# A change to a kernel

A Trainium2 kernel in raw Bass. Each change is traced through the code before it is run; then its result is given, and at the end why.

## The inputs

From the reference program:

~~~python
D_MODEL = 1024
BATCH = 1
SEQ = 256
DEPTH = 2
D_MIX = D_MODEL
D_POOL = D_MIX // 2
POOL_WINDOWS = (2, 4, 8, 16)
N_POOL_GROUPS = len(POOL_WINDOWS)
POOL_GROUP_DIM = D_POOL // N_POOL_GROUPS
D_ATTN = D_MIX - D_POOL
NA_HEAD_DIM = 32
NA_HEADS = D_ATTN // NA_HEAD_DIM
D_IN = D_POOL + 3 * D_ATTN
GRID_W = 64
NA_KH_MAX = 8
NA_KW = 16
D_FF = 4 * D_MODEL
N_EXPERTS = 8
TOP_K = 2
D_FF_EXPERT = (7 * D_MODEL) // 2
MOE_BLOCK = 256
RMS_EPS = 1e-6
N_DENSE = (DEPTH + 1) // 2
N_MOE = DEPTH // 2
kernel_name = 'hybrid_pool_natten_moe_encoder'
_drawn_inputs = setup_inputs
def setup_inputs(seed: int = 0) -> dict:
    key = jax.random.key(seed)
    ks = jax.random.split(key, 17)
    f32 = jnp.float32
    def nrm(k, shape, scale):
        return jax.random.normal(k, shape, f32) * scale
    def gain(k, shape):
        return 1.0 + 0.05 * jax.random.normal(k, shape, f32)
    return {
        'x': nrm(ks[0], (BATCH, SEQ, D_MODEL), 1.0),
        'mix_norm_pre': gain(ks[1], (DEPTH, D_MODEL)),
        'mix_norm_post': gain(ks[2], (DEPTH, D_MODEL)),
        'ffn_norm_pre': gain(ks[3], (DEPTH, D_MODEL)),
        'ffn_norm_post': gain(ks[4], (DEPTH, D_MODEL)),
        'w_in': nrm(ks[5], (DEPTH, D_MODEL, D_IN), D_MODEL ** -0.5),
        'pool_w': nrm(ks[6], (DEPTH, N_POOL_GROUPS, POOL_GROUP_DIM, POOL_GROUP_DIM), POOL_GROUP_DIM ** -0.5),
        'pool_scale': gain(ks[7], (DEPTH, D_POOL)),
        'na_rpb': nrm(ks[8], (DEPTH, NA_HEADS, 2 * NA_KH_MAX - 1, 2 * NA_KW - 1), 0.1),
        'w_out': nrm(ks[9], (DEPTH, D_MIX, D_MODEL), D_MIX ** -0.5),
        'dense_w_gate': nrm(ks[10], (N_DENSE, D_MODEL, D_FF), D_MODEL ** -0.5),
        'dense_w_up': nrm(ks[11], (N_DENSE, D_MODEL, D_FF), D_MODEL ** -0.5),
        'dense_w_down': nrm(ks[12], (N_DENSE, D_FF, D_MODEL), D_FF ** -0.5),
        'moe_router': nrm(ks[13], (N_MOE, D_MODEL, N_EXPERTS), D_MODEL ** -0.5),
        'moe_w_gate': nrm(ks[14], (N_MOE, N_EXPERTS, D_MODEL, D_FF_EXPERT), D_MODEL ** -0.5),
        'moe_w_up': nrm(ks[15], (N_MOE, N_EXPERTS, D_MODEL, D_FF_EXPERT), D_MODEL ** -0.5),
        'moe_w_down': nrm(ks[16], (N_MOE, N_EXPERTS, D_FF_EXPERT, D_MODEL), D_FF_EXPERT ** -0.5),
    }
def setup_inputs(seed=0):
    import zlib
    import numpy as np
    out = dict(_drawn_inputs(seed))
    spreads = {}
    factors = {}
    for name, (base, spread) in spreads.items():
        noise = np.random.default_rng([zlib.crc32(name.encode()), seed]).standard_normal(out[name].shape)
        drawn = base * np.exp(spread * noise) if base else spread * noise
        out[name] = __import__('jax').numpy.asarray(drawn.astype(out[name].dtype))
    for name, factor in factors.items():
        out[name] = (out[name] * factor).astype(out[name].dtype)
    return out
~~~

## The kernel

This version passes the check below. Parts that the changes do not touch are left out, as marked.

~~~python
from contextlib import ExitStack
import concourse.bass as bass
from concourse import mybir
from concourse.alu_op_type import AluOpType as ALU
ACT = mybir.ActivationFunctionType
AX = mybir.AxisListType
F32 = mybir.dt.float32
F32R = mybir.dt.float32r
I32 = mybir.dt.int32
P = 128
D = 1024
DT = D // P
S = 256
NT = S // P
DEPTH = 2
C4 = 512
C2 = 256
HEADS = 16
HD = 32
ROWS, COLS = 4, 64
QC = 32
WIN = 40
# ... lines 23 to 29 stand in the diff
FE = 3584
DBLOCKS = 4096 // C4
NE = 8
CAP = 96
# ... lines 34 to 38 left out
FH = FE // 2
FJ = FH // 4
DJ = D // 4
# ... lines 42 to 45 left out
RING = 3
STAGE = 3
MIX_LOADS = 6
DENSE_LOADS = 3 * DBLOCKS
# ... lines 50 to 56 stand in the diff
    for b in range(1, blocks):
        order += [("gate", b), ("down", b - 1), ("up", b)]
    return order + [("down", blocks - 1)]
DENSE = ffn_order(DBLOCKS)
UNITS = 3 * DT
EXTRA_TURNS = UNITS // EXTRA_SLOTS
HALF_UNITS = DT // 2
BANKS = 2 * TG
PARTS = BANKS - 1
assert UNITS % EXTRA_SLOTS == 0 and HALF_UNITS * UNIT == FT * D
# ... lines 67 to 69 left out
K_EDGE = K_MASK + 2 * WIN
# ... lines 71 to 75 left out
K_ZERO = K_CAP + NE
K_EPS = K_ZERO + 2
# ... lines 78 to 81 left out
def hybrid_encoder(nc, x, mix_pre, mix_post, ffn_pre, ffn_post, w_in, pool_w, pool_scale, rpb,
                   w_out, d_gate, d_up, d_down, router, e_gate, e_up, e_down, consts, out):
    with ExitStack() as ctx:
        def sem(name):
            return ctx.enter_context(nc.semaphore(name))
        plan_top = [-(-nc.sbuf_base // 32) * 32]
        def sb(name, shape, dt=F32, over=None, skip=0):
            size = 4
            for n in shape[1:]:
                size *= n
            if over is None:
                at = plan_top[0]
                plan_top[0] += -(-size // 32) * 32
            else:
                at = addr[over] + skip
            addr[name] = at
            return nc.alloc_sbuf_tensor_at(name, shape, dt, offset=at)
        addr = {}
        bias = sb("bias", [P, HEADS * 2 * ROWS * WIN])
        qT = sb("qT", [P, 4, S])
        kT = sb("kT", [P, 4, S])
        vv = sb("vv", [P, NT, C4])
        win_a = sb("win_a", [P, S + 2 * POOL_PAD])
        win_b = sb("win_b", [P, S + 2 * POOL_PAD])
        ring = sb("ring", [P, RING, 8 * C4])
        w_hi = sb("w_hi", [P, STAGE, 8 * C2], F32R)
        w_lo = sb("w_lo", [P, STAGE, 8 * C2], F32R)
# ... lines 109 to 119 stand in the diff
        cols = sb("cols", [P, 8])
        st = sb("st", [P, 64])
        prob = sb("prob", [P, 2, 4, ROWS, COLS])
        poolw = sb("poolw", [P, 4, P])
        ypT_lo = sb("ypT_lo", [P, 4, S], F32R)
# ... lines 125 to 130 left out
        item_gate = sb("item_gate", [P, NT, ITEMS + 1])
        cur = sb("cur", [P, 3, NT])
        plan = sb("plan", [1, 8], I32)
# ... lines 134 to 144 stand in the diff
        hT_full = sb("hT_full", [P, DT, S], over="hT_hi")
        lgT = sb("lgT", [P, S], over="poolw", skip=4 * (DT * CAP + TG * DJ))
        ypT_hi = sb("ypT_hi", [P, 4, S], F32R, over="hT_hi")
        yaT_hi = sb("yaT_hi", [P, 4, S], F32R, over="hT_lo")
        yaT_lo = sb("yaT_lo", [P, 4, S], F32R, over="hT_lo", skip=4 * 4 * S)
        dhid_hi = sb("dhid_hi", [P, 4, S], F32R, over="qT")
        dhid_lo = sb("dhid_lo", [P, 4, S], F32R, over="kT")
        dsilu = sb("dsilu", [P, 2, C4], over="vv")
        facc = sb("facc", [P, NT, D], over="prob")
        hid = sb("hid", [P, 2, TG, FJ], over="hT_hi")
        e = hid[:, :, :, :].rearrange("p h s (t r) -> p h s t r", r=Q)
        hidp = sb("hidp", [P, 2, FT, Q], over="hT_hi", skip=4 * 2 * TG * FJ)
        xT = sb("xT", [P, TG, DT, Q], over="poolw")
        y = sb("y", [P, TG, DJ], over="poolw", skip=4 * DT * CAP)
        pickw = sb("pickw", [P, NT, TG * P], over="poolw", skip=4 * (DT * CAP + TG * DJ))
        pick = sb("pick", [P, NT, CAP], over="poolw", skip=4 * (DT * CAP + TG * DJ + NT * TG * P))
        spread = sb("spread", [P, NT, TG, P], over="gpre")
        units = [sb(f"unit{k}", [P, UNIT], over="bias", skip=4 * UNIT * k) for k in range(SLOTS)]
# ... lines 163 to 173 left out
        before = cst[:, K_LT:K_LT + 64].rearrange("p (e f) -> p e f", e=NE)
# ... lines 175 to 191 left out
        def columns_half(ap, c):
            return ap.rearrange("p (t n) -> p t n", t=DT)[:, :, c * C2:(c + 1) * C2]
        def halves(seq, rows_first):
            out_ = []
            for c in range(2):
                n = 2 * seq + c
                src = ring[:, seq % RING, :]
                hi, lo = w_hi[:, n % STAGE, :], w_lo[:, n % STAGE, :]
                if rows_first:
                    out_.append((src[:, c * 8 * C2:(c + 1) * 8 * C2], hi, lo))
                else:
                    out_.append((columns_half(src, c), hi.rearrange("p (t n) -> p t n", t=DT),
                                 lo.rearrange("p (t n) -> p t n", t=DT)))
            return out_
        def rows_first(seq):
            j = seq % (MIX_LOADS + DENSE_LOADS)
# ... lines 208 to 214 stand in the diff
        hi_ready = sem("hi_ready")
        split_ready = sem("split_ready")
        half_done = sem("half_done")
        cst_landed = sem("cst_landed")
# ... lines 219 to 224 stand in the diff
        rwords_landed = [[sem(f"rwords_landed{layer}_{i}") for i in range(4)] for layer in range(DEPTH)]
        bias_part = sem("bias_part")
        cols_tp = sem("cols_tp")
        cols_ready = sem("cols_ready")
        squares = sem("squares")
        rms_pre = sem("rms_pre")
        hs_ready = sem("hs_ready")
        hs_tp = sem("hs_tp")
        hT_hi_ready = sem("hT_hi_ready")
        hT_ready = sem("hT_ready")
# ... lines 235 to 259 left out
        h_ready = sem("h_ready")
# ... lines 261 to 288 left out
        product_done = sem("product_done")
        e_ready = sem("e_ready")
        y_act = sem("y_act")
# ... lines 292 to 308 stand in the diff
            for k in range(g + 1):
                n -= 1 << k
                dst = bufs[k % 2]
                link(eng.tensor_tensor(dst[:, 0:n], src[:, 0:n], src[:, (1 << k):(1 << k) + n], ALU.add))
                src = dst
            at = POOL_PAD - w // 2
            mean = src[:, at:at + S]
            link(eng.tensor_scalar(mean, mean, 1.0 / w, None, ALU.mult))
            ends = bass.AP(src, mean.offset, [list(mean.ap[0]), [S - 8, 2], [1, 8]])
            link(eng.tensor_tensor(ends, ends, edge[:, g], ALU.mult))
            return eng.tensor_tensor(delta[:, g, :], mean, uT[:, g, POOL_PAD:POOL_PAD + S], ALU.subtract)
        MH = 2 * MOE0
        def quad(j):
            return slice(Q * j, Q * (j + 1))
        def bank(half, s):
            return (pa, pb, pc)[s][:, half * C4:half * C4 + FJ]
# ... lines 325 to 334 left out
        def unit_loads(i, u):
            if isinstance(i, int):
                return (i * UNITS + u) // SLOTS + 1
            slot = u % EXTRA_SLOTS
            return (i - NE) * EXTRA_TURNS + (-(-(NE * UNITS - slot) // SLOTS) + u // EXTRA_SLOTS + 1)
# ... lines 340 to 342 left out
        down_out = (pd[:, 0:DJ], pd[:, C4:C4 + DJ], pd[:, DJ:2 * DJ])
        comb_out = (pb[:, 0:C4], pb[:, C4:2 * C4], pc[:, 0:C4], pc[:, C4:2 * C4])
        last_out = (pc[:, 0:C4], pc[:, C4:2 * C4], pd[:, 0:C4], pd[:, C4:2 * C4])
        end_out = ((pa[:, 0:DJ], pa[:, C4:C4 + DJ], pb[:, 0:DJ], pb[:, C4:C4 + DJ]),
                   (pc[:, 0:DJ], pc[:, C4:C4 + DJ], pd[:, 0:DJ], pd[:, C4:C4 + DJ]))
        def by_bank(ap):
            return ap.rearrange("p (b n) -> p b n", b=4)
        total = [psum[:, 4 * C4 * t:4 * C4 * (t + 1)].rearrange("p (b n) -> p b n", b=4)[:, :, 0:DJ] for t in range(NT)]
        block = ctx.enter_context(nc.Block())
        @block.sync
# ... lines 353 to 365 stand in the diff
            for layer in range(DEPTH):
                s0 = mixing_first_load(layer)
# ... lines 368 to 376 stand in the diff
                    for j, (what, b) in enumerate(DENSE):
                        cut = slice(b * C4, (b + 1) * C4)
                        if what == "down":
# ... lines 380 to 383 left out
            def load_unit(i, expert, u):
                part, v = u // DT, u % DT
                if part == 2:
                    src = e_down[0, expert].rearrange("e (h p t) n -> p (e h) (t n)", h=2, p=P)
                    at = v % HALF_UNITS * UNIT
                    src = src[:, v // HALF_UNITS, at:at + UNIT]
                else:
                    src = (e_gate, e_up)[part][0, expert].rearrange("e (t p) n -> p (e t) n", p=P)[:, v, :]
                slot = unit_slot(i, u)
                sp.dma_start(units[slot][:, :], src).then_inc(unit_landed[slot], 16)
            zeroth = slice(0, 1)
            sp.wait_ge(scored, GROUPS * DEPTH)
            load_unit(0, zeroth, 0)
            sp.wait_ge(delta_dve_ready, DEPTH)
            load_unit(0, zeroth, 1)
            sp.wait_ge(pv_done, GROUPS * DEPTH)
            sp.wait_ge(delta_ready, 3 * DEPTH)
            for u in range(2, 5):
                sp.wait_ge(split_ready, 2 * (MOE0 - 4 + u))
                load_unit(0, zeroth, u)
            for u in range(5, 9):
                sp.wait_ge(half_done, MH - max(7 - u, 0))
# ... lines 406 to 411 stand in the diff
            sp.wait_ge(order_ready, 1)
            for i in range(1, NE):
                expert = bass.ds(sp.value_load(order[0:1, i:i + 1], min_val=0, max_val=NE - 1), 1)
# ... lines 415 to 420 stand in the diff
                with sp.If(n < extra):
                    expert = bass.ds(sp.value_load(plan[0:1, bass.ds(n, 1)], min_val=0, max_val=NE - 1), 1)
                    for u in range(UNITS):
                        sp.wait_ge(unit_done, (n + NE) * UNITS + max(u - EXTRA_SLOTS + 1, 0))
                        load_unit(n + NE, expert, u)
            for t in range(NT):
                sp.wait_ge(h_ready, 2 * 3 + t + 1)
                sp.dma_start(out[0, t * P:(t + 1) * P, :], h[:, t, :]).then_inc(out_landed, 16)
            sp.wait_ge(out_landed, 16 * NT)
        @block.gpsimd
        def _(pool):
            steps = [0]
            def link(ins):
                steps[0] += 1
                ins.then_inc(pool_step, 1)
# ... lines 436 to 443 stand in the diff
                if n:
                    pool.wait_ge(h_ready, 2 * n)
                pool.dma_start(gpost[:, :], src.partition_broadcast(P)).then_inc(gpost_landed, 16)
            def build_bias(layer):
                for quarter in range(4):
                    pool.wait_ge(rwords_landed[layer][quarter], 64)
# ... lines 450 to 456 stand in the diff
                    if layer and quarter < 2:
                        load_rwords(pool, layer, quarter + 2)
            def window_means(layer):
# ... lines 460 to 465 left out
            def plan_items():
# ... lines 467 to 501 left out
                for src, mine, dst in ((pos, item_slot, item_pos), (gates, item_gates, item_gate)):
# ... lines 503 to 505 left out
                    pool.tensor_copy(dst[:, :, 1:NE], te(mine)[:, :, 1:NE]).then_inc(items_ready, 1)
# ... lines 507 to 527 left out
                for n in range(EXTRA):
                    for src, dst in ((slots, item_pos), (item_gates, item_gate)):
                        link(pool.tensor_scalar(own, item, float(n + 1), None, ALU.is_equal))
                        link(pool.tensor_tensor(own, own, src, ALU.mult))
                        sum_last(dst[:, :, NE + n:NE + n + 1], te(own), NE)
# ... lines 533 to 539 left out
                    compare(tmp8, numbers, row[:, n:n + 1].broadcast_to([P, NE]), ALU.is_equal)
                    link(pool.tensor_tensor(tmp8, tmp8, item_expert, ALU.mult))
                    sum_last(row[:, n:n + 1], tmp8, NE)
                link(pool.tensor_copy(row[:, 7:8], inc[:, 7:8]))
# ... lines 544 to 566 stand in the diff
                    load_rwords(pool, 1, 1)
                    build_bias(1)
                    load_gpost(2)
                    load_gpre(3)
# ... lines 571 to 573 left out
        def _(pe):
            mm = pe.matmul
            def product(dst, still, moving, start, stop):
                mm(dst, still[0], moving[0], start=start, stop=False)
                mm(dst, still[0], moving[1], start=False, stop=False)
                return mm(dst, still[1], moving[0], start=False, stop=stop)
# ... lines 580 to 582 left out
            def open_half(n, dsts, half):
                w = [a.rearrange("p (t n) -> p t n", t=DT) for a in (w_hi[:, half % STAGE, :], w_lo[:, half % STAGE, :])]
                pe.wait_ge(hT_hi_ready, 4 * n + 4)
                pe.wait_ge(hi_ready, half + 1)
                for kind, (k, tok) in enumerate(((0, hT_hi), (0, hT_lo), (1, hT_hi))):
                    if kind == 2:
                        pe.wait_ge(split_ready, half + 1)
                    for f in range(2):
                        for dt in range(DT):
                            if kind == 1 and f == 0 and dt % 4 == 0:
                                pe.wait_ge(hT_ready, 4 * n + 3 + dt // 4)
# ... lines 594 to 596 left out
            def transposes(n):
                for t in range(NT):
                    bank = (pc, pd)[t]
                    for dt in range(DT):
                        if dt == 0 and n:
                            pe.wait_ge(hs_half, 2 * (n - 1) + t + 1)
                        elif dt == (4 if n else 0):
                            pe.wait_ge(hs_ready, 2 * n + t + 1)
# ... lines 605 to 612 stand in the diff
                    if part == 0 and f >= 2:
                        pe.wait_ge((fill_act, fill_dve)[f % 2], 4 * layer + f // 2)
# ... lines 615 to 622 stand in the diff
                            moving = [w[:, dt, :] for w in parts]
                        else:
                            still = [w[:, dt, part * P:(part + 1) * P] for w in parts]
                            moving = tok
                        ins = product(dst, still, moving, dt == 0, dt == DT - 1)
                    if part == 1:
                        ins.then_inc(half_done, 1)
                def scores(g):
# ... lines 631 to 636 left out
                    for mi in range(2):
                        for ri in range(2):
# ... lines 639 to 642 left out
                            at = ri * C4 + mi * C2
# ... lines 644 to 706 left out
                            if (j, half) != (0, 2):
                                ins.then_inc(half_done if j else bank_done, 1)
                if layer == 0:
# ... lines 710 to 716 stand in the diff
                    fill(f, 1)
                pe.wait_ge(cols_ready, 1)
                for g in range(GROUPS):
# ... lines 720 to 725 left out
                    elif g == 5:
                        values(1)
                    elif g == 7:
# ... lines 729 to 734 left out
                pe.wait_ge(poolw_landed, 16 * (layer + 1))
# ... lines 736 to 792 left out
            def routing():
                pe.wait_ge(router_landed, 16)
                pe.wait_ge(hT_hi_ready, 4 * 3 + 2)
                for half in range(2):
                    if half:
                        pe.wait_ge(hT_ready, 4 * 3 + 2)
# ... lines 799 to 863 left out
            def expert_item(i, groups, before, after, first=False, last=False, extra=False):
                def landed(u):
                    pe.wait_ge(unit_landed[unit_slot(i, u)], unit_loads(i, u) * 16)
                def project_tokens(dt, u, half, s):
                    w = units[unit_slot(i, u)]
                    for j in range(4):
                        at = half * FH + j * FJ
# ... lines 871 to 873 left out
                def project_hidden(half, u, tiles, s):
                    for t in tiles:
                        for j in range(4):
                            at = t * D + j * DJ
# ... lines 878 to 886 left out
                for dt in range(DT):
# ... lines 888 to 895 left out
                    ins.then_inc(unit_done, 1)
# ... lines 897 to 901 left out
                for dt in range(DT):
# ... lines 903 to 911 left out
                    ins.then_inc(unit_done, 1)
                if not first:
                    pe.wait_ge(y_act, i)
                for v in range(0, DT, 2):
# ... lines 916 to 934 left out
                    ins.then_inc(unit_done, 1)
# ... lines 936 to 940 left out
                    ins.then_inc(unit_done, 1)
                if last or extra:
                    combine_end(i, groups)
            pe.wait_ge(cst_landed, 16)
# ... lines 945 to 952 left out
            for i in range(NE):
                g = [ITEM_CAP[n] // Q for n in (max(i - 1, 0), i)] + [ITEM_CAP[i + 1] // Q if i + 1 < NE else TG]
                expert_item(i, g[1], g[0], g[2], first=i == 0, last=i == NE - 1)
# ... lines 956 to 960 left out
        def _(act):
            counts = {"split": 0, "squares": 0}
            def split_to(n):
# ... lines 964 to 991 stand in the diff
                act.activation(dst, (pc, pd)[t][:, k * C4:(k + 1) * C4].rearrange("p (a n) -> p a n", a=4),
                               ACT.Copy).then_inc(hT_hi_ready, 1)
            def square(dst, src, c):
                counts["squares"] += 1
                act.activation(dst, src, ACT.Square, accum_out=st[:, c:c + 1]).then_inc(squares, 1)
            def root_of_sums(c):
                act.wait_ge(squares, counts["squares"])
                return act.activation(st[:, c:c + 1], st[:, c:c + 1], ACT.Sqrt, scale=1.0 / D,
                                      bias=st[:, 16 + c:17 + c])
            def norm_pair(n, value):
                act.preload_act_table(ACT.Sqrt)
                if n == 1:
                    act.wait_ge(bias_part, 8 * DEPTH)
                for t in range(NT):
# ... lines 1006 to 1016 left out
                    for j in range(2):
                        act.wait_ge((h_half, h_ready)[j], 2 * n + t + 1)
                        square((junk if n == 2 else pt23)[:, t, j * C4:(j + 1) * C4], h[:, t, j * C4:(j + 1) * C4], pre + 16 * (1 - j))
                    act.wait_ge(sum_ready, 4 * n + 2 * t + 2)
                    root_of_sums(pre).then_inc(rms_pre, 1)
# ... lines 1022 to 1024 left out
            def last_norm(value):
                act.preload_act_table(ACT.Sqrt)
                for t in range(NT):
                    act.wait_ge(comb_done, value + t)
                    rms(by_bank(pt23[:, t, :]), total[t], 14 + t).then_inc(rms_post, 1)
            def mixing(layer):
                h0 = 2 * mixing_first_load(layer)
                def fill_q():
                    act.wait_ge(half_done, h0 + 1)
                    for m in range(2):
                        dst = qT[:, m, :].rearrange("p (b r c) -> p r b c", b=2, r=ROWS)
                        ins = act.activation(dst, query_order(pc[:, m * S:(m + 1) * S]), ACT.Copy, scale=HD ** -0.5)
                    ins.then_inc(fill_act, 1)
                def fill(f, dst):
                    act.wait_ge(half_done, h0 + f + 1)
                    act.activation(dst, pc[:, 0:C4].rearrange("p (a n) -> p a n", a=2), ACT.Copy).then_inc(fill_act, 1)
                def exps(g):
                    b = g // 4
                    act.wait_ge(negmax_ready, GROUPS * layer + g + 1)
                    for m in range(4):
                        p = prob[:, g % 2, m, :, WIN0 * b:WIN0 * b + WIN]
                        ins = act.activation(p, p, ACT.Exp, bias=negmax[:, g % 2, m:m + 1],
                                             accum_out=sums[:, g % 2, m:m + 1])
                    ins.then_inc(exp_done, 1)
                def probs_out(g):
# ... lines 1050 to 1052 left out
                    act.activation(pt(g % 4)[:, 1], pb[:, C4:2 * C4].rearrange("p (m q) -> p m q", m=4),
                                   ACT.Copy).then_inc(pt_act, 1)
                def heads(part, pairs):
                    act.wait_ge(pv_done, GROUPS * layer + pairs)
                    hi, _, src = heads_out(part)
                    act.activation(hi, src, ACT.Copy).then_inc(yaT_hi_ready, 1)
# ... lines 1059 to 1090 left out
            def dense():
                h0 = 2 * MIX_LOADS
                for j, (what, b) in enumerate(DENSE):
                    for c in range(2):
# ... lines 1095 to 1097 left out
                        if what == "gate":
# ... lines 1099 to 1101 left out
                            act.activation(dsilu[:, c, :], pc[:, c * C4:(c + 1) * C4], ACT.Silu).then_inc(
                                dsilu_ready, 1)
                        elif what == "up":
                            act.wait_ge(dprod_ready, 2 * b + c + 1)
                            act.activation(dhid_hi[:, 2 * c:2 * c + 2, :],
                                           dsilu[:, c, :].rearrange("p (f n) -> p f n", f=2), ACT.Copy).then_inc(
                                dhid_hi_ready, 1)
            def spread_in(i, groups, bank, combined_before):
# ... lines 1110 to 1112 left out
                act.activation(spread[:, :, 0:groups, :], bank[:, :].rearrange("p (t s n) -> p t s n", t=NT, n=P)[
                    :, :, 0:groups, :], ACT.Copy).then_inc(spread_ready, 1)
            def expert_item(i, groups, first=False, last=False, extra=False):
                if last:
                    spread_in(i, groups, pc, i)
                for half in range(2):
                    for s in range(groups):
                        if (half, s) == (1, groups - 1):
                            act.wait_ge(unit_done, i * UNITS + DT)
# ... lines 1122 to 1125 left out
                if not last:
                    spread_in(i, groups, pa, None if first else ends(i) - 1 if extra else i)
                act.wait_ge(unit_done, i * UNITS + UNITS)
                both = pd[:, :].rearrange("p (b n) -> p b n", b=2)[:, :, 0:DJ]
                ins = act.activation(y[:, 0:2, :], both, ACT.Copy)
                if groups == TG:
# ... lines 1132 to 1138 stand in the diff
            act.preload_act_table(ACT.Silu)
            dense()
            norm_pair(1, 2 * (MIX_LOADS + DENSE_LOADS))
# ... lines 1142 to 1146 left out
            for i in range(NE):
                expert_item(i, ITEM_CAP[i] // Q, first=i == 0, last=i == NE - 1)
# ... lines 1149 to 1155 left out
        def _(dve):
            counts = {"step": 0, "split": 0}
            def link(ins):
                counts["step"] += 1
                ins.then_inc(dve_step, 1)
                dve.wait_ge(dve_step, counts["step"])
            def split_to(n):
                while counts["split"] < n:
                    k = counts["split"]
                    dve.wait_ge(hi_ready, k + 1)
                    src, hi, lo = halves(k // 2, rows_first(k // 2))[k % 2]
                    dve.tensor_tensor(lo, src, hi.bitcast(F32), ALU.subtract).then_inc(split_ready, 1)
                    counts["split"] += 1
# ... lines 1169 to 1183 stand in the diff
                if n == 3:
                    dve.wait_ge(hs_tp, 4 * n + 2 * t + k + 1)
                    dve.tensor_copy(hT_full[part], src).then_inc(hT_ready, 1)
                    return
                dve.wait_ge(hT_hi_ready, 4 * n + 2 * t + k + 1)
                dve.tensor_tensor(hT_lo[part], src, hT_hi[part].bitcast(F32), ALU.subtract).then_inc(hT_ready, 1)
            def residual_part(t, j, c):
                cut = slice(j * C4, (j + 1) * C4)
                return dve.scalar_tensor_tensor(out=h[:, t, cut], in0=hs[:, t, cut], scalar=st[:, c:c + 1],
                                                in1=h[:, t, cut], op0=ALU.mult, op1=ALU.add)
            def mean_and_eps(c):
                s = st[:, 16 + c:17 + c]
# ... lines 1196 to 1202 stand in the diff
                    for j in range(2):
                        cut = slice(j * C4, (j + 1) * C4)
                        dve.wait_ge(squares, base + j + 1)
                        if j == 0:
                            mean_and_eps(post)
                        ins = dve.tensor_tensor(hs[:, t, cut], (pa, pb)[t][:, cut], gpost[:, cut], ALU.mult)
# ... lines 1209 to 1212 left out
                    residual_part(t, 1, post).then_inc(h_ready, 1)
                    dve.wait_ge(squares, base + 3)
                    mean_and_eps(pre)
                    if t:
                        tokens_lo(n + 1, 0, n // 2)
                    dve.wait_ge(rms_pre, 2 * (n + 1) + t + 1)
                    rms_inverse(pre)
                    for j in range(2):
                        cut = slice(j * C4, (j + 1) * C4)
                        dve.scalar_tensor_tensor(out=hs[:, t, cut], in0=h[:, t, cut], scalar=st[:, pre:pre + 1],
                                                 in1=gpre[:, cut], op0=ALU.mult, op1=ALU.mult).then_inc(
                            (hs_half, hs_ready)[j], 1)
                for t, k in ((0, 1), (1, 0), (1, 1)) if n < 2 else ((1, 1),):
                    tokens_lo(n + 1, t, k)
            def last_norm(value):
                dve.wait_ge(gpost_landed, 16 * 4)
                for t in range(NT):
                    dve.wait_ge(comb_done, value + t)
                    dve.wait_ge(squares, 27 + t)
                    link(dve.tensor_tensor(by_bank(hs[:, t, :]), total[t], by_bank(gpost[:, :]), ALU.mult))
                    dve.wait_ge(rms_post, 2 * 3 + t + 1)
                    rms_inverse(14 + t)
                    dve.scalar_tensor_tensor(out=h[:, t, :], in0=hs[:, t, :], scalar=st[:, 14 + t:15 + t],
                                             in1=h[:, t, :], op0=ALU.mult, op1=ALU.add).then_inc(h_ready, 1)
            def mixing(layer):
                h0 = 2 * mixing_first_load(layer)
                def fill_q():
                    dve.wait_ge(half_done, h0 + 2)
                    for m in range(2, 4):
                        dst = qT[:, m, :].rearrange("p (b r c) -> p r b c", b=2, r=ROWS)
                        ins = dve.tensor_scalar(dst, query_order(pc[:, m * S:(m + 1) * S]), HD ** -0.5, None, ALU.mult)
                    ins.then_inc(fill_dve, 1)
                def fill(f, dst):
                    dve.wait_ge(half_done, h0 + f + 1)
# ... lines 1247 to 1254 stand in the diff
                        c = WIN if b == 0 else 0
                        dve.memset(prob[:, g % 2, :, :, c:c + COLS - WIN].rearrange("p m i j -> p (m i) j"), 0.0)
                    dve.wait_ge(qk_done, GROUPS * layer + g + 1)
                    win = prob[:, g % 2, :, :, WIN0 * b:WIN0 * b + WIN]
                    sc = pa[:, :].rearrange("p (m n) -> p m n", m=4)[:, :, 0:ROWS * WIN].rearrange(
                        "p m (i j) -> p m i j", i=ROWS)
                    bs = bias[:, :].rearrange("p (k m b i j) -> p k m b i j", k=4, m=4, b=2, i=ROWS)[:, g % 4, :, b]
# ... lines 1262 to 1266 left out
                def normalise(g):
                    win = prob[:, g % 2, :, :, WIN0 * (g // 4):WIN0 * (g // 4) + WIN]
# ... lines 1269 to 1280 left out
                def heads(part):
                    dve.wait_ge(yaT_hi_ready, 3 * layer + part + 1)
                    hi, lo, src = heads_out(part)
                    dve.tensor_tensor(lo, src, hi.bitcast(F32), ALU.subtract).then_inc(yaT_ready, 1)
# ... lines 1285 to 1317 left out
            def dense():
                h0 = 2 * MIX_LOADS
                for j, (what, b) in enumerate(DENSE):
                    for c in range(2):
# ... lines 1322 to 1324 left out
                        if what == "up":
# ... lines 1326 to 1328 left out
                            dve.tensor_tensor(buf, buf, pd[:, c * C4:(c + 1) * C4], ALU.mult).then_inc(dprod_ready, 1)
                            dve.wait_ge(dhid_hi_ready, 2 * b + c + 1)
                            dve.tensor_tensor(dhid_lo[:, 2 * c:2 * c + 2, :], buf.rearrange("p (f n) -> p f n", f=2),
                                              dhid_hi[:, 2 * c:2 * c + 2, :].bitcast(F32), ALU.subtract).then_inc(
                                dhid_ready, 1)
            def routing():
# ... lines 1335 to 1354 left out
                lower = before.unsqueeze(1).broadcast_to([P, NT, NE, NE])
# ... lines 1356 to 1372 left out
                dve.tensor_tensor(te(sh), te(lg), m1.unsqueeze(2).broadcast_to([P, NT, NE]),
                                  ALU.subtract).then_inc(lshift_ready, 1)
# ... lines 1375 to 1393 left out
            def make_picks(i, groups):
                at, nxt = [slice(n, n + 1) if isinstance(n, int) else bass.ds(n, 1) for n in (i, i + 1)]
# ... lines 1396 to 1410 left out
            def combined(i, outs):
                dve.wait_ge(comb_done, i + 1)
                dve.wait_ge(facc_done, i + 1)
                for j in range(4):
                    part = facc[:, :, j * DJ:(j + 1) * DJ]
# ... lines 1416 to 1421 left out
            def hidden(i, half, s, groups):
# ... lines 1423 to 1428 left out
                if (half, s) == (1, groups - 1):
                    dve.wait_ge(unit_done, i * UNITS + 2 * DT)
# ... lines 1431 to 1485 left out
def shape_constants():
# ... lines 1487 to 1493 left out
    for b in range(2):
        first = np.clip(QC - 1 - p % QC + QC * b - KWIN // 2, 0, COLS - KWIN)[:, None]
# ... lines 1496 to 1513 left out
def kernel(**inputs):
# ... lines 1515 to 1519 left out
    for name in _INS:
        a = np.ascontiguousarray(inputs[name])
        arrays[f"in_{name}"] = a
        args.append(nc.dram_tensor(f"in_{name}", a.shape, mybir.dt.from_np(a.dtype), kind="ExternalInput").ap())
    consts = shape_constants()
    arrays["in_consts"] = consts
    args.append(nc.dram_tensor("in_consts", consts.shape, F32, kind="ExternalInput").ap())
    args.append(nc.dram_tensor("out", (1, S, D), F32, kind="ExternalOutput").ap())
# ... lines 1528 to 1530 left out
~~~

## The check

Each version is built for the chip and then run in the instruction-level simulator with its race detector on. The run must end, and the outputs must be finite and agree with the reference within bounds. A version can fail by a data race, a semaphore race, a deadlock, NaN or inf, wrong values, a read of memory that it has not written, or a refusal by the build. The simulator fills memory that was never written with NaN and refuses most reads of bytes that still belong to an earlier tile. The race detector takes semaphore waits and drains, with what follows from them, as order. Queue order serves between TensorE's matmuls and transposes, except in the row-tile case below; on another engine it does not order a compute instruction's write after an earlier compute instruction's read, whatever the distance. It also counts as data races, when nothing orders them, two engines on one PSUM bank and 32-partition quadrant, reads included; two matmuls from different row tiles of one tiling mode into one bank and quadrant; and two Pool instructions in which different Q7 cores both read or both write the same 16 partitions, the cores being counted from each operand's start partition. A wait on an engine's compute instruction covers its earlier compute instructions. Most reads of SBUF or PSUM bytes last written under another tensor's name are refused, padding included.

## Change 1, to the kernel above

~~~diff
--- before.py
+++ after.py
@@ -23,7 +23,9 @@
 WIN0 = 24
 KWIN = 16
 RPB_H, RPB_R = 15 * 31, 31
-RW = 3 * RPB_H + 3 * RPB_R + (WIN - 1) + 8 + 1
+SEEN = 3 * RPB_R + (WIN - 1) + 8 + 1
+WORDS = -(-4 * 4 * SEEN // 32) * 32
+RW = 3 * RPB_H + SEEN
 MASKED = -1e30
 EPS = 1e-6
 POOL_PAD = 8
@@ -50,7 +52,7 @@
 MOE0 = 2 * MIX_LOADS + DENSE_LOADS
 assert 2 * MOE0 % STAGE == 0
 UNIT = FE
-SLOTS = 10
+SLOTS = 11
 EXTRA_SLOTS = 8
 def ffn_order(blocks):
     order = [("gate", 0), ("up", 0)]
@@ -109,11 +111,11 @@
         uT = sb("uT", [P, 4, S + 2 * POOL_PAD])
         pt23 = sb("pt23", [P, 2, D])
         h = sb("h", [P, NT, D])
+        gpost = sb("gpost", [P, D])
         hs = sb("hs", [P, NT, D])
         hT_hi = sb("hT_hi", [P, DT, S], F32R)
         hT_lo = sb("hT_lo", [P, DT, S], F32R)
         gpre = sb("gpre", [P, D])
-        gpost = sb("gpost", [P, D])
         router_sb = sb("router_sb", [P, DT, Q])
         cst = sb("cst", [P, K_ALL])
         rows = sb("rows", [8, P])
@@ -134,11 +136,10 @@
         order = sb("order", [1, 8], I32)
         assert plan_top[0] <= nc.sbuf_usable_end
         pt01 = sb("pt01", [P, 2, D], over="hs")
-        assert 4 * RW <= 4 * 2 * D
-        rwords = (sb("rwords_a", [P, RW], over="pt23"),
-                  sb("rwords_b", [P, RW], over="ypT_lo"),
-                  sb("rwords_c", [P, RW], over="prob"),
-                  sb("rwords_d", [P, RW], over="vv"))
+        assert max(4 * RW, 3 * WORDS) <= 4 * 2 * D
+        rwords = [sb("rwords_a", [P, RW], over="pt23"), sb("rwords_b", [P, RW], over="ypT_lo")]
+        words0 = [sb(f"words0_{k}", [P, 4 * SEEN], over="pt23", skip=WORDS * k) for k in range(3)]
+        words0.append(sb("words0_3", [P, 4 * SEEN], over="ypT_lo"))
         junk = sb("junk", [P, NT, D], over="hT_lo")
         win_c = sb("win_c", [P, S + 2 * POOL_PAD], over="qT")
         win_d = sb("win_d", [P, S + 2 * POOL_PAD], over="qT", skip=2048)
@@ -208,7 +209,7 @@
             return 4 <= j < MIX_LOADS or (j >= MIX_LOADS and DENSE[j - MIX_LOADS][0] == "down")
         psum = ctx.enter_context(nc.psum_tensor("psum", [P, 8 * C4], F32))
         pa, pb, pc, pd = (psum[:, 2 * C4 * n:2 * C4 * (n + 1)] for n in range(4))
-        half_landed = sem("half_landed")
+        half_landed = [sem(f"half_landed{i}") for i in range(2)]
         w_landed = [sem(f"w_landed{i}") for i in range(RING)]
         unit_landed = [sem(f"unit_landed{i}") for i in range(SLOTS)]
         unit_done = sem("unit_done")
@@ -219,6 +220,7 @@
         x_landed = sem("x_landed")
         rows_landed = sem("rows_landed")
         poolw_landed = sem("poolw_landed")
+        gpre0_landed = sem("gpre0_landed")
         gpre_landed = sem("gpre_landed")
         gpost_landed = sem("gpost_landed")
         router_landed = sem("router_landed")
@@ -292,17 +294,25 @@
         comb_done = sem("comb_done")
         facc_done = sem("facc_done")
         out_landed = sem("out_landed")
+        h_parked = sem("h_parked")
+        h_back = sem("h_back")
+        gpost_back = sem("gpost_back")
         def word_buffer(layer, quarter):
-            return rwords[quarter % 2 if layer else quarter]
+            return rwords[quarter % 2] if layer else words0[quarter]
         def load_rwords(eng, layer, quarter):
             n = 4 * layer + quarter
             first = layer * HEADS * RPB_H + 4 * quarter * RPB_H + 7 * RPB_R + RPB_R // 2 - 8
             if layer:
                 eng.wait_ge(bias_part, 2 * (n - 1))
             for r in range(ROWS):
-                src = bass.AP(rpb.tensor, first - RPB_R * r - (QC - 1), [[1, QC], [1, RW]])
-                eng.dma_start(word_buffer(layer, quarter)[QC * r:QC * (r + 1), :], src).then_inc(
-                    rwords_landed[layer][quarter], 16)
+                at = first - RPB_R * r - (QC - 1)
+                dst = word_buffer(layer, quarter)[QC * r:QC * (r + 1), :]
+                if layer:
+                    src = bass.AP(rpb.tensor, at, [[1, QC], [1, RW]])
+                else:
+                    src = bass.AP(rpb.tensor, at, [[1, QC], [RPB_H, 4], [1, SEEN]])
+                    dst = dst.rearrange("p (h n) -> p h n", h=4)
+                eng.dma_start(dst, src).then_inc(rwords_landed[layer][quarter], 16)
         def window_delta(eng, link, layer, g, bufs):
             w = 2 << g
             src, n = uT[:, g, :], S + 2 * POOL_PAD
@@ -353,13 +363,17 @@
         def _(sp):
             sp.dma_start(h[:, :, :], x[0].rearrange("(t p) n -> p t n", p=P)).then_inc(x_landed, 16)
             sp.dma_start(cst[:, :], consts).then_inc(cst_landed, 16)
+            sp.dma_start(gpre[:, :], mix_pre[0].partition_broadcast(P)).then_inc(gpre0_landed, 16)
             def load(seq, src, tiles):
                 if seq >= RING:
                     sp.wait_ge(split_ready, 2 * (seq - RING) + 2)
                 dst = ring[:, seq % RING, :].rearrange("p (t n) -> p t n", t=tiles)
-                if seq == 0:
-                    sp.dma_start(dst[:, :, 0:C2], src[:, :, 0:C2]).then_inc(half_landed, 16)
+                if seq < 2:
+                    sp.dma_start(dst[:, :, 0:C2], src[:, :, 0:C2]).then_inc(half_landed[seq], 16)
                     dst, src = dst[:, :, C2:C4], src[:, :, C2:C4]
+                if seq == 1:
+                    for quarter in range(4):
+                        load_rwords(sp, 0, quarter)
                 sp.dma_start(dst, src).then_inc(w_landed[seq % RING], 16)
             def by_tile(w):
                 return w.rearrange("(t p) n -> p t n", p=P)
@@ -368,9 +382,6 @@
                 wi, wo = by_tile(w_in[layer]), by_tile(w_out[layer])
                 for j, c in enumerate((1, 2, 3, 0)):
                     load(s0 + j, wi[:, :, c * C4:(c + 1) * C4], DT)
-                    if layer == 0 and j == 1:
-                        for quarter in range(4):
-                            load_rwords(sp, 0, quarter)
                 load(s0 + 4, wo[:, 4:8, :], 4)
                 load(s0 + 5, wo[:, 0:4, :], 4)
                 if layer == 0:
@@ -406,6 +417,9 @@
                 load_unit(0, zeroth, u)
             sp.wait_ge(rms_post, 2 * 3)
             load_unit(0, zeroth, 9)
+            sp.wait_ge(h_parked, 16 * NT)
+            sp.wait_ge(hs_ready, 2 * 4)
+            load_unit(0, zeroth, 10)
             for u in range(SLOTS, UNITS):
                 sp.wait_ge(unit_done, u - SLOTS + 1)
                 load_unit(0, zeroth, u)
@@ -415,6 +429,9 @@
                 for u in range(UNITS):
                     sp.wait_ge(unit_done, i * UNITS + u - SLOTS + 1)
                     load_unit(i, expert, u)
+            sp.wait_ge(unit_done, max(n for n in range(NE * UNITS) if n % SLOTS == SLOTS - 1) + 1)
+            sp.dma_start(h[:, :, :], out[0].rearrange("(t p) n -> p t n", p=P)).then_inc(h_back, 16)
+            sp.dma_start(gpost[:, :], ffn_post[1].partition_broadcast(P)).then_inc(gpost_back, 16)
             sp.wait_ge(plan_ready, 1)
             extra = sp.value_load(plan[0:1, 7:8], min_val=0, max_val=EXTRA)
             with sp.Fori(0, EXTRA) as n:
@@ -436,8 +453,7 @@
                 pool.wait_ge(pool_step, steps[0])
             def load_gpre(n):
                 src = (mix_pre if n % 2 == 0 else ffn_pre)[n // 2]
-                if n:
-                    pool.wait_ge(hs_ready, 2 * n)
+                pool.wait_ge(hs_ready, 2 * n)
                 pool.dma_start(gpre[:, :], src.partition_broadcast(P)).then_inc(gpre_landed, 16)
             def load_gpost(n):
                 src = (mix_post if n % 2 == 0 else ffn_post)[n // 2]
@@ -450,7 +466,7 @@
                     for b in range(2):
                         at = word_buffer(layer, quarter)[:, 8 - 8 * b:]
                         words = bass.AP(at.tensor, at.offset,
-                                        [list(at.ap[0]), [RPB_H, 4], [RPB_R, ROWS], [1, WIN]])
+                                        [list(at.ap[0]), [RPB_H if layer else SEEN, 4], [RPB_R, ROWS], [1, WIN]])
                         m = mask[:, b, :].unsqueeze(1).unsqueeze(1).broadcast_to([P, 4, ROWS, WIN])
                         first = 8 * (quarter // 2) + quarter % 2
                         pool.tensor_tensor(biasv[:, first:first + 7:2, b], words, m, ALU.add).then_inc(bias_part, 1)
@@ -544,23 +560,28 @@
                 for a, pad in ((item_pos, -1.0), (item_gate, 0.0)):
                     link(pool.memset(a[:, :, ITEMS], pad))
                 pool.tensor_copy(plan[0:1, :], row[0:1, :]).then_inc(plan_ready, 1)
-            load_gpre(0)
             pool.dma_start(rows[:, :], pool_scale.rearrange("l (t p) -> (l t) p", p=P)).then_inc(rows_landed, 16)
             link(pool.memset(uT[:, :, :], 0.0))
             for layer in range(DEPTH):
                 if layer:
                     pool.wait_ge(pmix_done, layer)
-                pool.dma_start(poolw[:, :, :], pool_w[layer].rearrange("g c d -> c g d")).then_inc(poolw_landed, 16)
-                if layer == 0:
+                else:
                     pool.wait_ge(cst_landed, 16)
                     build_bias(0)
                     load_gpost(0)
                     load_gpre(1)
+                pool.dma_start(poolw[:, :, :], pool_w[layer].rearrange("g c d -> c g d")).then_inc(poolw_landed, 16)
+                if layer == 0:
                     link(pool.memset(router_sb[:, :, :], 0.0))
                     pool.dma_start(router_sb[:, :, 0:NE], router[0].rearrange("(t p) e -> p t e", p=P)).then_inc(
                         router_landed, 16)
                 window_means(layer)
-                load_gpost(2 * layer + 1)
+                if layer == 0:
+                    load_gpost(1)
+                else:
+                    for t in range(NT):
+                        pool.wait_ge(h_ready, 2 * 2 + t + 1)
+                        pool.dma_start(out[0, t * P:(t + 1) * P, :], h[:, t, :]).then_inc(h_parked, 16)
                 if layer == 0:
                     load_gpre(2)
                     load_rwords(pool, 1, 0)
@@ -605,8 +626,6 @@
                         ins = pe.transpose(bank[:, dt * P:(dt + 1) * P], hs[:, t, dt * P:(dt + 1) * P], ident)
                         if dt % 4 == 3:
                             ins.then_inc(hs_tp, 1)
-                if n == 0:
-                    pe.wait_ge(hT_ready, 3)
             def mixing(layer):
                 h0 = 2 * mixing_first_load(layer)
                 def fill(f, part):
@@ -615,8 +634,6 @@
                     parts = [w.rearrange("p (t n) -> p t n", t=DT) for w in split_half(h0 + f)]
                     dst = pc[:, (f % 2) * C4 + part * C2:(f % 2) * C4 + (part + 1) * C2]
                     for dt in range(DT):
-                        if (f, part, dt, layer) == (0, 0, 4, 0):
-                            pe.wait_ge(hT_ready, 4)
                         tok = (hT_hi[:, dt, :], hT_lo[:, dt, :])
                         if f in (4, 5):
                             still = [a[:, part * P:(part + 1) * P] for a in tok]
@@ -710,7 +727,7 @@
                     pe.wait_ge(rows_landed, 16)
                     pe.transpose(pb[:, 0:8], rows[:, :], ident[0:8, 0:8]).then_inc(cols_tp, 1)
                 for f in range(4):
-                    if f == 0 and layer:
+                    if f == 0:
                         open_half(2 * layer, (pc[:, 0:C2], pc[:, C2:C4]), h0)
                         continue
                     fill(f, 0)
@@ -964,28 +981,37 @@
                 while counts["split"] < n:
                     k = counts["split"]
                     seq, c = k // 2, k % 2
-                    if k == 0:
-                        act.wait_ge(half_landed, 16)
-                    elif c == 0 or k == 1:
+                    if seq < 2 and c == 0:
+                        act.wait_ge(half_landed[seq], 16)
+                    elif c == 0 or seq < 2:
                         act.wait_ge(w_landed[seq % RING], 16 * (seq // RING + 1))
                     if k >= STAGE:
                         act.wait_ge(half_done, k - STAGE + 1)
                     src, hi, _ = halves(seq, rows_first(seq))[c]
                     act.activation(hi, src, ACT.Copy).then_inc(hi_ready, 1)
                     counts["split"] += 1
+            def root(s):
+                return act.activation(s, s, ACT.Sqrt, scale=1.0 / D, bias=cst[:, K_EPS:K_EPS + 1])
             def rms(dst, src, c):
                 counts["squares"] += 1
                 s = st[:, c:c + 1]
                 act.activation(dst, src, ACT.Square, accum_out=s).then_inc(squares, 1)
                 act.wait_ge(squares, counts["squares"])
-                return act.activation(s, s, ACT.Sqrt, scale=1.0 / D, bias=cst[:, K_EPS:K_EPS + 1])
+                return root(s)
             def first_norm():
-                for t in range(NT):
-                    act.wait_ge(x_landed, 16)
-                    rms(hs[:, t, :], h[:, t, :], t).then_inc(rms_pre, 1)
-                for t in range(NT):
-                    for k in range(2):
-                        tokens_hi(0, t, k)
+                act.wait_ge(x_landed, 16)
+                for t in range(NT):
+                    counts["squares"] += 1
+                    act.activation(hs[:, t, :], h[:, t, :], ACT.Square, accum_out=st[:, t:t + 1]).then_inc(squares, 1)
+                    act.wait_ge(squares, counts["squares"])
+                    if t == 0:
+                        act.wait_ge(cst_landed, 16)
+                    root(st[:, t:t + 1]).then_inc(rms_pre, 1)
+                for k in range(2):
+                    act.wait_ge(hs_tp, k + 1)
+                    act.activation(hT_hi[:, 4 * k:4 * k + 4, 0:P], pc[:, k * C4:(k + 1) * C4].rearrange(
+                        "p (a n) -> p a n", a=4), ACT.Copy).then_inc(hT_hi_ready, 1)
+                split_to(1)
             def tokens_hi(n, t, k):
                 act.wait_ge(hs_tp, 4 * n + 2 * t + k + 1)
                 dst = (hT_full if n == 3 else hT_hi)[:, 4 * k:4 * k + 4, t * P:(t + 1) * P]
@@ -1132,7 +1158,6 @@
                     ins = act.activation(y[:, 2, :], down_out[2], ACT.Copy)
                 ins.then_inc(y_act, 1)
             act.preload_act_table(ACT.Sqrt)
-            act.wait_ge(cst_landed, 16)
             first_norm()
             mixing(0)
             norm_pair(0, 2 * MIX_LOADS)
@@ -1169,15 +1194,28 @@
             def rms_inverse(c):
                 link(dve.reciprocal(st[:, c:c + 1], st[:, c:c + 1]))
             def first_norm():
-                dve.wait_ge(gpre_landed, 16)
+                dve.wait_ge(gpre0_landed, 16)
                 for t in range(NT):
                     dve.wait_ge(rms_pre, t + 1)
                     rms_inverse(t)
                     dve.scalar_tensor_tensor(out=hs[:, t, :], in0=h[:, t, :], scalar=st[:, t:t + 1], in1=gpre[:, :],
                                              op0=ALU.mult, op1=ALU.mult).then_inc(hs_ready, 1)
-                for t in range(NT):
-                    for k in range(2):
-                        tokens_lo(0, t, k)
+                def part(t, k):
+                    return (slice(None), slice(4 * k, 4 * k + 4), slice(t * P, (t + 1) * P))
+                def turned(t, k):
+                    return (pc, pd)[t][:, k * C4:(k + 1) * C4].rearrange("p (a n) -> p a n", a=4)
+                def lower(t, k):
+                    dve.tensor_tensor(hT_lo[part(t, k)], turned(t, k), hT_hi[part(t, k)].bitcast(F32),
+                                      ALU.subtract).then_inc(hT_ready, 1)
+                for k in range(2):
+                    dve.wait_ge(hT_hi_ready, k + 1)
+                    lower(0, k)
+                for k in range(2):
+                    dve.wait_ge(hs_tp, 2 + k + 1)
+                    dve.tensor_copy(hT_hi[part(1, k)], turned(1, k)).then_inc(hT_hi_ready, 1)
+                for k in range(2):
+                    dve.wait_ge(hT_hi_ready, 2 + k + 1)
+                    lower(1, k)
             def tokens_lo(n, t, k):
                 part = (slice(None), slice(4 * k, 4 * k + 4), slice(t * P, (t + 1) * P))
                 src = (pc, pd)[t][:, k * C4:(k + 1) * C4].rearrange("p (a n) -> p a n", a=4)
@@ -1196,7 +1234,7 @@
                 dve.tensor_scalar(s, s, 1.0 / D, EPS, ALU.mult, ALU.add).then_inc(sum_ready, 1)
             def norm_pair(n, value):
                 dve.wait_ge(gpost_landed, 16 * (n + 1))
-                dve.wait_ge(gpre_landed, 16 * (n + 2))
+                dve.wait_ge(gpre_landed, 16 * (n + 1))
                 for t in range(NT):
                     post, pre = 8 + 2 * n + t, 2 * (n + 1) + t
                     base = 2 + 8 * n + 4 * t
@@ -1247,8 +1285,8 @@
                     dve.tensor_copy(dst, pc[:, C4:2 * C4].rearrange("p (a n) -> p a n", a=2)).then_inc(fill_dve, 1)
                 def add_bias(g):
                     b = g // 4
-                    if g == 0:
-                        dve.wait_ge(bias_part, 8 * (layer + 1))
+                    if g in (0, 2):
+                        dve.wait_ge(bias_part, 8 * layer + 4 + 2 * g)
                     if g >= 2:
                         dve.wait_ge(tp1_done, GROUPS * layer + g - 1)
                     if g % 4 < 2:
~~~

### Trace

1. Hunks in order.
- `SEEN`, `WORDS`, `RW`: word buffer sizes. `SLOTS` 10 to 11.
- `gpost` moves to sit between `h` and `hs`. `rwords` drops to two buffers, and `words0` adds four small ones over `pt23` and `ypT_lo`.
- `half_landed` becomes a pair; new semaphores `gpre0_landed`, `h_parked`, `h_back`, `gpost_back`. `load_rwords` gathers four heads of `SEEN` words for layer 0.
- Sync: first `gpre` load, half loads for seq 0 and 1, words issued inside seq 1, a load of unit 10, a reload of `h` and `gpost`.
- Pool: `load_gpre` always waits, `build_bias` head stride, `poolw` later, `load_gpost(3)` replaced by parking `h` in `out`.
- PE: two `hT_ready` waits removed, `open_half` used for layer 0.
- ACT and DVE: new `first_norm`, half waits, `gpre_landed` thresholds, `bias_part` thresholds.

2. Word buffers. SEEN = 93+39+8+1 = 141, so a buffer is 4*4*141 = 2256 bytes and WORDS = 2272. Three take 6816 of the 8192 bytes of `pt23`. Do the Pool reads stay inside? With b=0 the offset is 8, and the last element is 8+93+39 = 140, below 141; the head stride is `SEEN`. The lowest source offset, for quarter 0, is 217+15-8-93-31 = 100, so it is not negative. RW is still 1536.

3. Can layer 1 words overwrite layer 0 words too early? `eng.wait_ge(bias_part, 2 * (n - 1))` gives 6 at n=4: three quarters of two increments, exactly the three buffers in `pt23`. At n=5 it gives 8, covering `words0_3`. Both hold.

4. Bias thresholds. Quarter 0 writes heads 0,2,4,6 and quarter 1 heads 1,3,5,7, since `first = 8 * (quarter // 2) + quarter % 2`. `add_bias(g)` reads k = g%4, heads 4k to 4k+3. So four increments cover g=0,1 and eight cover g=2,3. The new values are 4 and 8 for layer 0, 12 and 16 for layer 1. The writes of `pt(2)` into `pt23` follow `add_bias(2)`, which has waited for 8. The writer of `ypT_lo` is in left-out lines.

5. Where does unit 10 land? Offsets from `bias`: 20480, qT 24576, kT 28672, vv 32768, win_a 33856, win_b 34944, ring 84096, w_hi 108672, w_lo 133248, uT 137600, pt23 145792, h 153984, gpost 158080. Unit 10 spans 143360 to 157696: the tail of `pt23`, all of `h`, and most of `gpost`, ending before `hs`. It therefore destroys live `h`, which is why `h` is parked.

6. Is the parking ordered? Pool waits `h_ready` 5 and 6, the last residual of `norm_pair(2)`, then copies to `out`. SP waits `h_parked` 32 and `hs_ready` 8 (2 from `first_norm`, 6 from three norm pairs), so DVE has finished with `h` and `gpost`. ACT's squares of `h` precede `rms_pre`, on which DVE waited. The `pt23` tail is covered by the earlier `rms_post` wait. The overwrite itself is ordered.

7. The restore. The largest n below 192 with n % 11 = 10 is 186, so SP waits `unit_done` 187, after the last read of slot 10. It then loads `h` (`h_back`) and `gpost` (`gpost_back`). Extras use slots 0 to 7 and miss those bytes. Who waits on `h_back` or `gpost_back`? No changed line does. `last_norm` lies between the hunks at 1196 and 1247 and is unchanged.

8. So `last_norm` on DVE begins with `dve.wait_ge(gpost_landed, 16 * 4)`. Which DMAs increment `gpost_landed`? Only `load_gpost`. Before: `load_gpost(0)`, `load_gpost(2 * layer + 1)` for layers 0 and 1, and `load_gpost(2)`: four loads, 64, matching the constant. After: layer 0 runs `load_gpost(0)`, `load_gpost(1)` and `load_gpost(2)`. Layer 1 takes the `else` branch, which only parks `h`. That makes three loads, 48. The replacement load on SP increments `gpost_back`. Could unprinted Pool lines add one? They are unchanged, and the old total already reached 64 with exactly the four norm gains. The norm pairs wait for 16, 32 and 48 and pass; 64 is never reached.

9. What follows? DVE stops before its first `h_ready` increment of `last_norm`. SP then waits `h_ready` 7 with the value at 6 and never issues the output DMA. Nothing else raises either semaphore.

10. Could another fault stop the run earlier? First norm: ACT copies both halves of `pc` and DVE waits `hT_hi_ready` 1 and 2 before its low parts, then `hs_tp` 3 and 4 before copying from `pd`, raising `hT_hi_ready` to 3 and 4. The ACT and DVE increments are therefore ordered. `open_half` waits for 4, which covers the earlier DVE reads of `pc`, and waits for `hT_ready` 3 and 4 before the low tokens. The removed PE waits are replaced there. The DVE copy from PSUM to SBUF is a legal operand pair.

11. Gains: `gpre` is loaded by SP under `gpre0_landed`; `load_gpre(1)` waits `hs_ready` 2, after both DVE reads. The `gpre_landed` thresholds 16, 32, 48 match loads 1, 2, 3. The moved `poolw` load still gives one landing per layer.

12. Ring halves: for seq 0 and 1 the first half raises `half_landed[seq]`, the rest `w_landed[seq]`. ACT waits on the matching one for c=0 and c=1. `w_landed` still rises by 16 per turn.

13. Unit counts: slot 10's first use is load 1 and `range(SLOTS, UNITS)` starts at u=11 with `unit_done` 1, freeing slot 0. `unit_loads` uses `SLOTS` consistently. `unit_slot` is left out.

14. Weighing. The missing wait on `h_back` would be a race on `h`, but DVE never gets past the `gpost_landed` wait to touch it. The unreachable 64 is certain on every schedule and nothing earlier was found to fail. The forecast is a hang in `last_norm`, with SP stuck on `h_ready`.

Verdict before the run: it deadlocks (chance of passing: 3 in 100).

### Result

The version deadlocked.

~~~text
DeadlockException: Deadlock detected!
simulate(): machine quiescent with 5 timeline(s) still parked — deadlock:
  The program has branches, so an instruction said to be still to come may never run.
  Core 0: DVE is stuck at I-14303 (FusedRegOps, just before kernel.py:1270): gpost_landed (Sem126) is 48 and must be >= 64. Everything found on this core that adds to it has run; PL I-1333 (DMACopy, kernel.py:462) is the last in program order.
  Core 0: PE is stuck at I-14154 (EventSemaphore): barrier_Pool_Activation_PE_DVE_SP_release (Sem97) is 0 and must be >= 1. PL I-14161 (EventSemaphore) would add 4, but comes 1 instruction after I-14160, where PL is stuck.
  Core 0: PL is stuck at I-14160 (EventSemaphore, just after kernel.py:593): barrier_Pool_Activation_PE_DVE_SP_gather (Sem96) is 2 and must be >= 4. SP I-14157 (Drain, just after kernel.py:445) would add 1, but comes 3 instructions after I-1235, where SP is stuck; 1 more instruction would add to it.
  Core 0: SP is stuck at I-1235 (DMACopy, kernel.py:445): h_ready (Sem170) is 6 and must be >= 7. DVE I-14135 (TensorScalarPtr, kernel.py:1273) would add 1, but comes 5 instructions after I-14303, where DVE is stuck; 1 more instruction would add to it.
  Core 0: ACT is stuck at I-14152 (EventSemaphore, just after kernel.py:994): barrier_Pool_Activation_PE_DVE_SP_release (Sem97) is 0 and must be >= 1. PL I-14161 (EventSemaphore) would add 4, but comes 1 instruction after I-14160, where PL is stuck.
~~~

## Trying a fix

Step 8 found it: DVE I-14303 waits for `gpost_landed` 64, yet three loads give 48. The gain now lands under `gpost_back`, and `h` under `h_back`, which step 7 saw nobody wait on. `last_norm` must wait on both before it reads them.

~~~diff
--- before.py
+++ after.py
@@ -1264,5 +1264,6 @@
                     tokens_lo(n + 1, t, k)
             def last_norm(value):
-                dve.wait_ge(gpost_landed, 16 * 4)
+                dve.wait_ge(gpost_back, 16)
+                dve.wait_ge(h_back, 16)
                 for t in range(NT):
                     dve.wait_ge(comb_done, value + t)
~~~

SP issues each reload once, with 16 on its own semaphore, after `unit_done` 187 and before the extra items, so both waits are met without anything from `last_norm`. DVE then reads restored `h` and the last gain, and the output DMAs follow `h_ready` 7 and 8. The remaining risk is a race or stale-bytes refusal around slot 10 that the hang hid, since `unit_slot` and several readers are left out. The printed orders look complete. Chance of passing: 88 in 100.

The patched version passed the check.

The run confirms that both new waits are reached and that no race or stale-bytes refusal around slot 10 was hidden; it was not run on a chip. The patch cures the fault and keeps the eleventh slot, the parking and both reloads. It gives up nothing the change set out to do. Neither wait was tested alone, so the run does not prove that each is needed.

## Why change 1 failed

The deciding rule is the code's own count: a wait for at least a count is met only if the increments that remain add up to it. Before the change, a fourth `load_gpost` call supplied both the last gain and the last 16, and no unit slot reached into `h`, so `last_norm` needed no wait for `h`.

Lowering the constant to 48 would only have unblocked DVE and left both reloads unordered with its reads (not run).

The Trainium skill, in "Debugging Trainium Hangs", lists an unsatisfiable set of semaphore waits as a usual cause of hangs. A chip would hang too (not run).

The trace in hindsight. Steps 8 and 9 decided it, and both hold. The message confirms their counts, and also that no unprinted Pool line adds a fourth landing.

Step 7 also found that no changed line waits on `h_back` or `gpost_back`, and step 14 named the race on `h` that the deadlock kept out of reach. The patched version waits on both semaphores, so it does not have that second fault.

Recounted and holding: unit 10 at 143360 to 157696, `unit_done` 187, and the bias thresholds 4, 8, 12 and 16.

Step 4 left the writer of `ypT_lo` open, and step 13 left `unit_slot` open. Step 4 also assumed the head layout of `biasv`, whose definition is not printed. The patched version's pass shows no fault from any of the three.

To carry over. When a load moves to another queue and gets a new semaphore, recount every wait on the old semaphore against the increments that remain, and find a wait on the new one before the first read of the loaded bytes.
